# A change to a kernel

A Trainium2 kernel in raw Bass. Each change is traced through the code before it is run; then its result is given, and at the end why.

## The inputs

From the reference program:

~~~python
D_MODEL = 1024
BATCH = 1
SEQ = 256
DEPTH = 2
D_MIX = D_MODEL
DIFF_HEADS = 4
DIFF_QK_DIM = D_MIX // 16
DIFF_V_DIM = 2 * DIFF_QK_DIM
RET_HEADS = 4
RET_K_DIM = D_MIX // 16
RET_V_DIM = D_MIX // 8
D_FF = ((8 * D_MODEL // 3 + 255) // 256) * 256
Q_BLOCK = 128
RET_CHUNK = 128
NORM_EPS = 1e-6
HALF_STEP = 0.5
LAMBDA_INIT_STD = 0.1
DIFF_QK_W = DIFF_HEADS * 2 * DIFF_QK_DIM
DIFF_V_W = DIFF_HEADS * DIFF_V_DIM
RET_QK_W = RET_HEADS * RET_K_DIM
RET_V_W = RET_HEADS * RET_V_DIM
IN_COLS = 2 * DIFF_QK_W + DIFF_V_W + 2 * RET_QK_W + 2 * RET_V_W
OUT_ROWS = DIFF_V_W + RET_V_W
kernel_name = 'hymba_diffattn_retention_macaron'
_drawn_inputs = setup_inputs
def setup_inputs(seed: int = 0) -> dict:
    key = jax.random.key(seed)
    ks = jax.random.split(key, 20)
    f32 = jnp.float32
    def normal(k, shape, scale):
        return jax.random.normal(k, shape, f32) * scale
    def gain(k, shape):
        return 1.0 + 0.02 * jax.random.normal(k, shape, f32)
    return {
        'x': normal(ks[0], (BATCH, SEQ, D_MODEL), 1.0),
        'norm_ffn1': gain(ks[1], (DEPTH, D_MODEL)),
        'w1_gate': normal(ks[2], (DEPTH, D_MODEL, D_FF), D_MODEL ** -0.5),
        'w1_up': normal(ks[3], (DEPTH, D_MODEL, D_FF), D_MODEL ** -0.5),
        'w1_down': normal(ks[4], (DEPTH, D_FF, D_MODEL), D_FF ** -0.5),
        'norm_mix': gain(ks[5], (DEPTH, D_MODEL)),
        'w_in': normal(ks[6], (DEPTH, D_MODEL, IN_COLS), D_MODEL ** -0.5),
        'lambda_q1': normal(ks[7], (DEPTH, DIFF_QK_DIM), LAMBDA_INIT_STD),
        'lambda_k1': normal(ks[8], (DEPTH, DIFF_QK_DIM), LAMBDA_INIT_STD),
        'lambda_q2': normal(ks[9], (DEPTH, DIFF_QK_DIM), LAMBDA_INIT_STD),
        'lambda_k2': normal(ks[10], (DEPTH, DIFF_QK_DIM), LAMBDA_INIT_STD),
        'diff_subln': gain(ks[11], (DEPTH, DIFF_V_DIM)),
        'w_out': normal(ks[12], (DEPTH, OUT_ROWS, D_MODEL), OUT_ROWS ** -0.5),
        'norm_ffn2': gain(ks[13], (DEPTH, D_MODEL)),
        'w2_gate': normal(ks[14], (DEPTH, D_MODEL, D_FF), D_MODEL ** -0.5),
        'w2_up': normal(ks[15], (DEPTH, D_MODEL, D_FF), D_MODEL ** -0.5),
        'w2_down': normal(ks[16], (DEPTH, D_FF, D_MODEL), D_FF ** -0.5),
        'norm_final': gain(ks[17], (D_MODEL,)),
    }
def setup_inputs(seed=0):
    import zlib
    import numpy as np
    out = dict(_drawn_inputs(seed))
    spreads = {}
    factors = {'norm_ffn1': 3.58,
     'lambda_q2': 4.459,
     'diff_subln': 13.26,
     'norm_ffn2': 5.569,
     'norm_final': 8.251}
    for name, (base, spread) in spreads.items():
        noise = np.random.default_rng([zlib.crc32(name.encode()), seed]).standard_normal(out[name].shape)
        drawn = base * np.exp(spread * noise) if base else spread * noise
        out[name] = __import__('jax').numpy.asarray(drawn.astype(out[name].dtype))
    for name, factor in factors.items():
        out[name] = (out[name] * factor).astype(out[name].dtype)
    return out
~~~

## The kernel

This version passes the check below. Parts that the changes do not touch are left out, as marked.

~~~python
from contextlib import ExitStack
import numpy as np
import concourse.bass as bass
from concourse import mybir
F32 = mybir.dt.float32
F32R = mybir.dt.float32r
BF16 = mybir.dt.bfloat16
U16 = mybir.dt.uint16
ALU = mybir.AluOpType
ACT = mybir.ActivationFunctionType
P = 128
D, SEQ, DEPTH = 1024, 256, 2
TT = SEQ // P
KT = D // P
# ... lines 15 to 17 left out
HEADS = 4
# ... lines 19 to 23 left out
PIECE = 2048
RAW, SLOTS = 3, 6
AHEAD = 2
FFN_PIECES = 3 * STEPS
# ... lines 28 to 33 stand in the diff
LOOPED = (STEPS - 5) // 2
W0 = 2 * (PROJ - 1) + 4
SLOPES = [2.0 ** (-8.0 * (h + 1) / HEADS) for h in range(HEADS)]
LOG_DECAY = [float(np.log(1.0 - 2.0 ** (-5.0 - h))) for h in range(HEADS)]
# ... lines 38 to 40 left out
def build(nc, x_in, norm_ffn1, w1_gate, w1_up, w1_down, norm_mix, w_in, lam_q1, lam_k1, lam_q2, lam_k2,
          subln, w_out, norm_ffn2, w2_gate, w2_up, w2_down, norm_final, out):
    ctx = ExitStack()
    with ctx:
        def sb(name, shape, dt=F32):
            return ctx.enter_context(nc.sbuf_tensor(name, shape, dt))
        def sem(name):
            return ctx.enter_context(nc.semaphore(name))
# ... lines 49 to 52 left out
        wide = sb("wide", [P, TT, D])
        xT_hi = sb("xT_hi", [P, KT, SEQ], F32R)
        xT_lo = sb("xT_lo", [P, KT, SEQ], F32R)
        aT_hi = sb("aT_hi", [P, 4, SEQ], F32R)
        aT_lo = sb("aT_lo", [P, 4, SEQ], F32R)
        gT = sb("gT", [P, 3 * DEPTH * KT])
        hid = sb("hid", [P, 1024])
        silu_g = hid[:, 0:512].rearrange("p (t n) -> p t n", t=TT)
        hidden = hid[:, 512:1024].rearrange("p (t n) -> p t n", t=TT)
        dv = sb("dv", [P, TT, 512])
        rqk = sb("rqk", [P, TT, 512])
        rv = sb("rv", [P, TT, 512])
        gate = sb("gate", [P, TT, 512])
        qT = sb("qT", [P, HEADS, SEQ])
        kT = sb("kT", [P, HEADS, SEQ])
        rT = sb("rT", [P, 4, SEQ])
# ... lines 69 to 78 stand in the diff
        lams = qT[:, 0:2, :].rearrange("p a (b n) -> p (a b) n", b=2)
        gsub2 = sb("gsub2", [P, DEPTH, V])
        gsub = sb("gsub", [P, V])
        st = sb("st", [P, 64])
# ... lines 83 to 93 left out
        dq_dk = wide
        gain_rows = rv[0:3 * DEPTH * KT, 0, 0:P]
        gain = gate[:, :, :].rearrange("p t n -> p (t n)")
        def z(h, c, a, b):
            o = ((h % 2) * 2 + c) * 384
            return wide[:, :, :].rearrange("p t n -> p (t n)")[:, o + a:o + b]
        def probsT(h, a, b):
# ... lines 101 to 111 stand in the diff
        acc = [ctx.enter_context(nc.psum_tensor(f"acc{i}", [P, 512], F32)) for i in range(4)]
        gu = [ctx.enter_context(nc.psum_tensor(f"gu{i}", [P, 512], F32)) for i in range(2)]
        tp = [ctx.enter_context(nc.psum_tensor(f"tp{i}", [P, 512], F32)) for i in range(2)]
        raw_loaded = [sem(f"raw_loaded{i}") for i in range(RAW)]
        x_loaded = [sem(f"x_loaded{i}") for i in range(TT)]
        x_half_loaded = [sem(f"x_half_loaded{i}") for i in range(TT)]
        gains_loaded, gT_psum, gT_done = sem("gains_loaded"), sem("gT_psum"), sem("gT_done")
        half_loaded = [sem(f"half_loaded{i}") for i in range(AHEAD)]
        hi_half, lo_half = sem("hi_half"), sem("lo_half")
        lam_sums = sem("lam_sums")
        lam_loaded, gain_loaded, out_stored = (sem(n) for n in ("lam_loaded", "gain_loaded", "out_stored"))
        consts_made, pool_steps, decay_exp, lam_steps, lam_exped = (sem(n) for n in ("consts_made", "pool_steps", "decay_exp", "lam_steps", "lam_exped"))
        hi_done = sem("hi_done")
        lo_done = sem("lo_done")
        slot_free = sem("slot_free")
        acc_ready, x_new, xg_done, sq_done, rstd_done, xT_psum, xT_hi_done, xT_lo_done = (
            sem(n) for n in ("acc_ready", "x_new", "xg_done", "sq_done", "rstd_done", "xT_psum", "xT_hi_done", "xT_lo_done"))
        rstd_tmp, normed, x_first_hi, half_sq_done, eps_added = sem("rstd_tmp"), sem("normed"), sem("x_first_hi"), sem("half_sq_done"), sem("eps_added")
        gu_ready, silu_done, hidden_done, aT_read = (sem(n) for n in ("gu_ready", "silu_done", "hidden_done", "aT_read"))
        blocks_done, rows_out, rows_in, dT_hi_done, dT_lo_done = (sem(n) for n in ("blocks_done", "rows_out", "rows_in", "dT_hi_done", "dT_lo_done"))
# ... lines 132 to 144 stand in the diff
        end_sq_done, end_steps, end_summed, end_rstd_done, end_scaled = (sem(n) for n in ("end_sq_done", "end_steps", "end_summed", "end_rstd_done", "end_scaled"))
        mT_psum, mT_hi_done, mT_lo_done = sem("mT_psum"), sem("mT_hi_done"), sem("mT_lo_done")
        layer_vals, scores_seen = sem("layer_vals"), sem("scores_seen")
# ... lines 148 to 150 left out
        def _(sp):
# ... lines 152 to 156 left out
            def load(layer, it, pos, srcs, n=PIECE):
                sp.wait_ge(lo_done, LP * layer + SLOTS * it + pos + 1)
                dst = raw[:, pos % RAW, 0:n]
                for half, src in enumerate(srcs):
                    if len(srcs[0].shape) == 3 and srcs[0].shape[1] == 4:
                        d = dst.rearrange("p (k g n) -> p k g n", k=4, g=2)[:, :, half, :]
                    else:
                        d = dst[:, half * n // 2:(half + 1) * n // 2]
                        if len(src.shape) == 3:
                            d = d.rearrange("p (k n) -> p k n", k=src.shape[1])
                    sp.dma_start(d, src).then_inc(raw_loaded[pos % RAW], 16)
            def ffn(layer, base, wg, wu, wd):
# ... lines 169 to 173 left out
                def load_first():
                    for pos in range(AHEAD):
                        sp.wait_ge(lo_done, LP * layer + pos + 1)
                        for part, loaded in enumerate((half_loaded, raw_loaded)):
                            dst = raw[:, pos, part * 1024:(part + 1) * 1024].rearrange("p (k g n) -> p k g n", k=2, g=2)
                            for g, w in enumerate((wg, wu)):
                                rows = slice(pos * 512 + part * 256, pos * 512 + (part + 1) * 256)
                                sp.dma_start(dst[:, :, g, :], w[layer, rows, 0:CH].rearrange("(k p) n -> p k n", p=P)).then_inc(loaded[pos], 16)
# ... lines 182 to 204 left out
            for layer in range(DEPTH):
                ffn(layer, 0, w1_gate, w1_up, w1_down)
                for c in range(PROJ):
                    parts = 2 if c < PROJ - 1 else 4
# ... lines 209 to 220 stand in the diff
                sp.wait_ge(normed, i + 1)
                sp.dma_start(out[0, tt * P:(tt + 1) * P, cols], x[:, tt, cols]).then_inc(out_stored, 16)
            sp.wait_ge(out_stored, 16 * 2 * TT)
        @block.gpsimd
        def _(pool):
# ... lines 226 to 229 left out
                nc.gpsimd.tensor_tensor(rstd[:, tt:tt + 1], tmp[:, tt:tt + 1], neg_half[:, 0:1], ALU.pow).then_inc(rstd_done, 1)
            def head_factor(layer, i, when, count, done):
# ... lines 232 to 238 stand in the diff
            pool.wait_ge(pool_steps, 2)
            nc.gpsimd.affine_select(out=ident[:, :], in_=ident[:, :], compare_op=ALU.not_equal, fill=1.0, base=0,
                                    pattern=[[-1, P]], channel_multiplier=1).then_inc(consts_made, 1)
            nc.gpsimd.iota(decay[:, :, :], pattern=[[0, HEADS], [1, SEQ]], base=0, channel_multiplier=-1,
# ... lines 243 to 245 left out
            nc.gpsimd.affine_select(out=decay[:, :, :], in_=decay[:, :, :], compare_op=ALU.is_ge, fill=FAR, base=0,
                                    pattern=[[0, HEADS], [1, SEQ]], channel_multiplier=-1).then_inc(pool_steps, 1)
# ... lines 248 to 254 left out
            pool.wait_ge(pool_steps, 6 + HEADS + DEPTH)
            nc.gpsimd.affine_select(out=bias8[:, :, :], in_=bias8[:, :, :], compare_op=ALU.is_ge, fill=MASKED, base=P,
                                    pattern=[[0, HEADS], [-1, SEQ]], channel_multiplier=1).then_inc(consts_made, 1)
# ... lines 258 to 275 left out
            for i in range(6):
                n = QK >> (i + 1)
                dst = dots[:, :, :, 0:n] if n > 1 else lam_dot.rearrange("p (l m n) -> p m l n", m=2, n=1)
                pool.wait_ge(lam_sums, i + 1)
                nc.gpsimd.tensor_tensor(dst, dots[:, :, :, 0:n], dots[:, :, :, n:2 * n], ALU.add).then_inc(lam_sums, 1)
            for l in range(DEPTH):
                nc.gpsimd.tensor_scalar(gsub2[:, l, :], gsub2[:, l, :], 1.0 - LAM_INIT[l], None, ALU.mult).then_inc(lam_sums, 1)
# ... lines 283 to 292 stand in the diff
                if layer:
                    for tt in range(TT):
                        entry(3 * layer, tt)
                mixer_and_ffn2_entry(layer)
                if layer == DEPTH - 1:
                    pool.wait_ge(ro_done, TT * DEPTH)
# ... lines 299 to 308 left out
        def _(act):
            def split_hi(layer, pos, it=0, n=PIECE):
                act.wait_ge(raw_loaded[pos % RAW], 32 * (LP // RAW * layer + 2 * it + pos // RAW + 1))
                act.wait_ge(slot_free, LP * layer + SLOTS * it + pos + 1)
                nc.scalar.activation(w_hi[:, pos % SLOTS, 0:n], raw[:, pos % RAW, 0:n], ACT.Copy).then_inc(hi_done, 1)
            def first_half_hi(layer, pos):
# ... lines 315 to 317 left out
                nc.scalar.activation(w_hi[:, pos % SLOTS, 0:1024], raw[:, pos % RAW, 0:1024], ACT.Copy).then_inc(hi_half, 1)
# ... lines 319 to 324 left out
            def ahead(layer, pos, some=range(AHEAD)):
                for p_ in some:
                    if pos % LP:
                        split_hi(layer, pos + p_)
                    else:
                        split_first_hi(layer, pos + p_)
# ... lines 331 to 350 left out
            def ffn(layer, f, base):
# ... lines 352 to 362 left out
                def send(m, par):
                    act.wait_ge(blocks_done, 2 * m + 2)
                    act.dma_start(bounce[par, :, :, :], blocks[par][:, :, :, :, :].rearrange("p q t k n -> p q (t k n)")).then_inc(rows_out, 16)
                def fetch(m, par, guard=True):
                    act.wait_ge(rows_out, 16 * m + 16)
                    if guard:
                        act.wait_ge(dT_lo_done, 2 * m)
                    for q in range(4):
                        act.dma_start(hidT[32 * q:32 * q + 32, :, :, :, :].rearrange("c b t k n -> c b (t k n)"),
                                      bounce[par, :, q, :].rearrange("(b c) n -> c b n", b=4)).then_inc(rows_in, 16)
# ... lines 373 to 435 left out
            def head_squares(n, src, done):
                dst, half = h_ssq[:, 4 * n:4 * n + 4], n % 2
                for i in range(4):
                    ins = nc.scalar.activation(junk[:, (4 * half + i) * P:(4 * half + i + 1) * P], src[:, i * P:(i + 1) * P], ACT.Square, accum_out=dst[:, i:i + 1])
                ins.then_inc(done, 1)
            def mixer(layer):
                def read_proj(c, tt, dst, func=ACT.Copy):
                    if tt == 0:
                        act.wait_ge(proj_ready, PROJ * layer + c + 1)
                    else:
                        act.wait_ge(slot_free, SLOTS + LP * layer + MIX0 + (2 * c + 2 if c < PROJ - 1 else W0))
                    nc.scalar.activation(dst, gu[tt][:, :], func, scale=rstd[:, tt:tt + 1]).then_inc(proj_read, 1)
                def exps(h):
                    act.wait_ge(negmax_done, HEADS * layer + h + 1)
                    for t, (a, b) in enumerate(((0, 256), (256, 384))):
                        for c in range(2):
                            i = (h % 2) * 4 + 2 * t + c
# ... lines 453 to 480 stand in the diff
                read_proj(0, 0, dq_dk[:, 0, 0:512])
                prep(4)
                send(0, q_out)
                read_proj(0, 1, dq_dk[:, 1, 0:512])
                prep(5)
# ... lines 486 to 536 stand in the diff
            act.wait_ge(pool_steps, 5)
            for h in range(HEADS):
                nc.scalar.activation(decay[:, h, :], decay[:, h, :], ACT.Exp, bias=log_scale, scale=LOG_DECAY[h]).then_inc(decay_exp, 1)
            def first_x_hi(tt, half, bank):
# ... lines 541 to 588 left out
        def _(dve):
# ... lines 590 to 601 left out
            def ahead(layer, pos, some=range(AHEAD)):
                for p_ in some:
                    if pos % LP:
                        split_lo(layer, pos + p_)
                    else:
                        split_first_lo(layer, pos + p_)
# ... lines 608 to 639 left out
            def ffn(layer, f, base):
# ... lines 641 to 649 left out
                def to_blocks(e, m, par, tt, guard=True):
                    dve.wait_ge(hidden_done, e + tt + 1)
                    if guard:
                        dve.wait_ge(rows_out, 16 * m - 16)
                    nc.vector.transpose(blocks[par][:, :, tt, :, :].rearrange("p q k n -> p k q n"),
                                        hidden[:, tt, :].rearrange("p (k q n) -> p k q n", k=2, q=4)).then_inc(blocks_done, 1)
# ... lines 656 to 711 left out
            def mixer(layer):
                def prep(pos, n=PIECE):
                    split_lo(layer, MIX0 + pos, 0, n)
# ... lines 715 to 728 stand in the diff
                    dve.wait_ge(consts_made, 2)
                    for t, (a, b) in enumerate(((0, 256), (256, 384))):
# ... lines 731 to 737 left out
                    dve.wait_ge(max_done, 4 * (HEADS * layer + h + 1))
                    nc.vector.tensor_scalar(nmx[:, hs], mx[:, hs], -1.0, None, ALU.mult).then_inc(negmax_done, 1)
                def probs(h):
# ... lines 741 to 751 left out
                    for t, (a, b) in enumerate(((0, 256), (256, 384))):
                        i = (h % 2) * 4 + 2 * t + 1
                        dve.wait_ge(probs_part, 2 * g + t + 1)
                        nc.vector.scalar_tensor_tensor(z(h, 0, a, b), z(h, 1, a, b), rec[:, i:i + 1], z(h, 0, a, b),
                                                       ALU.mult, ALU.add).then_inc(probs_done, 1)
                def diff_norm(pair, src):
                    dve.wait_ge(o_rstd_done, 2 * layer + pair + 1)
                    for t in range(TT):
                        for hh in range(2):
                            i = 2 * t + hh
                            ins = nc.vector.scalar_tensor_tensor(
                                dv[:, t, (2 * pair + hh) * V:(2 * pair + hh + 1) * V], src[:, i * V:(i + 1) * V],
                                h_rstd[:, 4 * pair + i:4 * pair + i + 1], gsub[:, :], ALU.mult, ALU.mult)
                    ins.then_inc(o_done, 1)
                def mixed_lo(n, dst, hi, src):
                    dve.wait_ge(mT_hi_done, 4 * layer + n + 1)
                    lo_of(dst, src[:, :].rearrange("p (k n) -> p k n", k=4), hi, mT_lo_done)
                prep(2)
                prep(3)
                to_blocks(0, 1, dq_dk[:, 0, 0:512])
# ... lines 772 to 785 stand in the diff
                                        ALU.subtract).then_inc(layer_vals, 1)
# ... lines 787 to 832 stand in the diff
            dve.wait_ge(xT_psum, 1)
            nc.vector.tensor_tensor(xT_hi[:, 0:4, 0:P], tp[0][:, :].rearrange("p (k n) -> p k n", k=4),
                                    gT[:, 0:4].unsqueeze(2).broadcast_to([P, 4, P]), ALU.mult).then_inc(x_first_hi, 1)
            def first_x_lo(tt, half, bank, when, count):
# ... lines 837 to 878 left out
        def _(pe):
# ... lines 880 to 923 left out
            def project(layer, it, tt, pos, n_pieces, ready, hook=None, entry=None, halved=False, bank=None):
                kk = KT // n_pieces
                for h in range(n_pieces):
# ... lines 927 to 943 left out
                    for k in range(2 if tt == 0 and halved and h == 0 else 0, kk):
# ... lines 945 to 949 left out
                        if hook and kt == KT // 2:
                            hook()
                        cs, ts = slice(k * 512, (k + 1) * 512), slice(tt * P, (tt + 1) * P)
                        ins = three((bank or gu[tt])[:, :], xT_hi[:, kt, ts], xT_lo[:, kt, ts], w_hi[:, slot, cs], w_lo[:, slot, cs],
                                    kt == 0, kt == KT - 1)
                    if tt == 1:
# ... lines 956 to 966 stand in the diff
                                    w_hi[:, slot, cs], w_lo[:, slot, cs], first and k == 0, last and k == 1)
                    if (tt, half) == (1, 1):
                        ins.then_inc(slot_free, 1)
                    elif last:
                        ins.then_inc(acc_ready, 1)
                return ins
            def ffn(layer, f, base):
# ... lines 974 to 976 left out
                def up(e, it, pos, tt, par, hook=None, guard=True, entry=None):
                    bank = (gu, tp)[par][tt]
# ... lines 979 to 1039 left out
            def mixer(layer):
                q = 3 * layer + 1
                n_read = 2 * PROJ * layer
                def block_of(c, tt, hook=None):
                    if c:
                        pe.wait_ge(proj_read, n_read + 2 * c - 1 + tt)
                    project(layer, 0, tt, MIX0 + 2 * c, 2 if c < PROJ - 1 else 4, proj_ready, hook, None if c else q)
                def transposes(dst, srcs, done):
                    for i, src in enumerate(srcs):
                        ins = nc.tensor.transpose(dst[:, i * P:(i + 1) * P], src, ident[:, :])
                    ins.then_inc(done, 1)
                def four(src):
                    return [src[:, i * P:(i + 1) * P] for i in range(4)]
                def scores(h):
                    for a, b, qt in ((0, SEQ, 1), (SEQ, 384, 0)):
                        for c in range(2):
                            rows = slice(c * QK, (c + 1) * QK)
# ... lines 1057 to 1065 stand in the diff
                            ins = nc.tensor.matmul(cols, blk, vt, start=i == 0, stop=i == len(pairs) - 1)
                    ins.then_inc(done, 1)
                def diff_out(pair, bank):
                    todo = []
                    for t in range(TT):
                        for hh in range(2):
                            h = 2 * pair + hh
                            vs = slice(h * V, (h + 1) * V)
                            pairs = [(probsT(h, 256, 384), dv[:, 0, vs])] if t == 0 else \
# ... lines 1075 to 1120 stand in the diff
                        vs = slice(h * V, (h + 1) * V)
                        pairs = [(retT(h, 0, 128), rv[:, 0, vs])] if t == 0 else \
# ... lines 1123 to 1146 stand in the diff
                    nc.tensor.transpose(gu[1][:, 0:P], ident[:, :], ident[:, :])
            pe.wait_ge(consts_made, 1)
# ... lines 1149 to 1151 left out
            nc.tensor.transpose(gu[0][:, 0:n], gain_rows, ident[0:n, 0:n]).then_inc(gT_psum, 1)
# ... lines 1153 to 1181 left out
~~~

## The check

Each version is built for the chip and then run in the instruction-level simulator with its race detector on. The run must end, and the outputs must be finite and agree with the reference within bounds. A version can fail by a data race, a semaphore race, a deadlock, NaN or inf, wrong values, a read of memory that it has not written, or a refusal by the build. The simulator fills memory that was never written with NaN and refuses most reads of bytes that still belong to an earlier tile.

## Change 1, to the kernel above

~~~diff
--- before.py
+++ after.py
@@ -28,6 +28,8 @@
 PROJ = 6
 MIX_PIECES = 2 * (PROJ - 1) + 4 + 4
 MIX0 = FFN_PIECES
+BLOCK_COLS = (0, 1, 3, 4, 5, 2)
+OUT_ROWS = (2, 3, 0, 1)
 FFN2 = MIX0 + MIX_PIECES
 LP = FFN2 + FFN_PIECES
 assert LP % SLOTS == 0 and STEPS % 2 == 1
@@ -69,10 +71,12 @@
         bias8 = sb("bias8", [P, HEADS, SEQ])
         decay = sb("decay", [P, HEADS, SEQ])
         ident = sb("ident", [P, P])
+        probs_back = sb("probs_back", [P, 768])
         blocks = [kT[:, 2 * i:2 * i + 2, :].rearrange("p a n -> p (a n)").rearrange("p (q t k n) -> p q t k n", q=4, t=TT, k=2) for i in range(2)]
         hidT = qT[:, 2:4, :].rearrange("p a n -> p (a n)").rearrange("p (b t k n) -> p b t k n", b=4, t=TT, k=2)
         bounce = nc.dram_tensor("bounce", (2, P, 4, TT * 64), F32).ap()
-        turn_bounce = nc.dram_tensor("turn_bounce", (3, P, 4, P), F32).ap()
+        turn_bounce = nc.dram_tensor("turn_bounce", (6, P, 4, P), F32).ap()
+        probs_bounce = nc.dram_tensor("probs_bounce", (2, P, 4, 192), F32).ap()
         last_blocks = kT[:, 0:2, :].rearrange("p a n -> p (a n)").rearrange("p (t q k n) -> p t q k n", t=TT, q=4, k=2)
         last_hidT = kT[:, 2:4, :].rearrange("p a n -> p (a n)").rearrange("p (b t k n) -> p b t k n", b=4, t=TT, k=2)
         last_bounce = nc.dram_tensor("last_bounce", (TT, P, 4, 64), F32).ap()
@@ -101,11 +105,14 @@
             t = (qT, kT)[h % 2]
             return t[:, 2 * (h // 2):2 * (h // 2) + 2, :].rearrange("p a n -> p (a n)")[:, a:b]
         def turn_blocks(n):
-            t = (rv[:, 0, :], rv[:, 1, :], hid[:, 0:512])[n]
+            t = (rv[:, 0, :], rv[:, 1, :], dv[:, 0, :], dv[:, 1, :], wide[:, 1, 0:512], wide[:, 1, 512:1024])[n]
             return t.rearrange("p (q i n) -> p q i n", q=4, i=4)
         def turn_back(n):
-            t = (rqk[:, 0, :], rqk[:, 1, :], hid[:, 512:1024])[n]
+            t = gate[:, n, :] if n < 2 else hid[:, n % 2 * 512:(n % 2 + 1) * 512]
             return t.rearrange("p (b i n) -> p b i n", b=4, i=4)
+        def probs_blocks(pair):
+            t = (rqk, dv)[pair]
+            return t[:, :, :].rearrange("p t n -> p (t n)")[:, 0:768].rearrange("p (q h i n) -> p q h i n", q=4, h=2, i=3)
         def retT(h, a, b):
             t = hid[:, :] if h < 2 else rqk[:, :, :].rearrange("p t n -> p (t n)")
             return t[:, (h % 2) * 384 + a:(h % 2) * 384 + b]
@@ -132,13 +139,14 @@
         last_blocks_done, hT_hi_done, hT_lo_done = (sem(n) for n in ("last_blocks_done", "hT_hi_done", "hT_lo_done"))
         last_out, last_in = [sem(f"last_out{i}") for i in range(TT)], [sem(f"last_in{i}") for i in range(TT)]
         proj_ready, proj_read = sem("proj_ready"), sem("proj_read")
-        qkT_psum, qkT_done = sem("qkT_psum"), sem("qkT_done")
-        qr_blocks, q_out, r_out, q_in, r_in, q_turned, r_turned = (
-            sem(n) for n in ("qr_blocks", "q_out", "r_out", "q_in", "r_in", "q_turned", "r_turned"))
+        turned_blocks, probs_blocked = sem("turned_blocks"), sem("probs_blocked")
+        q_out, k_out, q_in, k_in, r_in, p_out, p_in = (sem(n) for n in ("q_out", "k_out", "q_in", "k_in", "r_in", "p_out", "p_in"))
+        r_out = [sem(f"r_out{i}") for i in range(TT)]
+        q_turned, k_turned, r_turned = (sem(n) for n in ("q_turned", "k_turned", "r_turned"))
         scores_ready, max_done, negmax_done, exp_done, rec_steps, probs_part, probs_done = (
             sem(n) for n in ("scores_ready", "max_done", "negmax_done", "exp_done", "rec_steps", "probs_part", "probs_done"))
-        probsT_psum, probsT_done, pv_ready, o_sq_done, o_rstd_done, o_done = (
-            sem(n) for n in ("probsT_psum", "probsT_done", "pv_ready", "o_sq_done", "o_rstd_done", "o_done"))
+        probsT_done, pv_ready, o_sq_done, o_rstd_done, o_done = (
+            sem(n) for n in ("probsT_done", "pv_ready", "o_sq_done", "o_rstd_done", "o_done"))
         ret_ready, retT_done, ro_ready, ro_sq_done, ro_rstd_done, ro_done = (
             sem(n) for n in ("ret_ready", "retT_done", "ro_ready", "ro_sq_done", "ro_rstd_done", "ro_done"))
         head_tmp = sem("head_tmp")
@@ -209,12 +217,12 @@
                     kk = KT // parts
                     for h in range(parts):
                         srcs = [w_in[layer, (h * kk + g * kk // 2) * P:(h * kk + (g + 1) * kk // 2) * P,
-                                     c * 512:(c + 1) * 512] for g in range(2)]
+                                     BLOCK_COLS[c] * 512:(BLOCK_COLS[c] + 1) * 512] for g in range(2)]
                         if kk == 4:
                             srcs = [s.rearrange("(k p) n -> p k n", p=P) for s in srcs]
                         load(layer, 0, MIX0 + 2 * c + h, srcs, kk * 512)
-                for w in range(4):
-                    load(layer, 0, MIX0 + W0 + w, [w_out[layer, (2 * w + k) * P:(2 * w + k + 1) * P, :] for k in range(2)])
+                for i, w in enumerate(OUT_ROWS):
+                    load(layer, 0, MIX0 + W0 + i, [w_out[layer, (2 * w + k) * P:(2 * w + k + 1) * P, :] for k in range(2)])
                 ffn(layer, FFN2, w2_gate, w2_up, w2_down)
             for i in range(2 * TT - 1):
                 tt, cols = i // 2, slice(i % 2 * 512, (i % 2 + 1) * 512)
@@ -232,7 +240,7 @@
                 fs = slice(4 * i, 4 * i + 4)
                 pool.wait_ge(when, count)
                 nc.gpsimd.tensor_scalar(h_tmp[:, fs], h_ssq[:, fs], 1.0 / V, EPS, ALU.mult, ALU.add).then_inc(head_tmp, 1)
-                pool.wait_ge(head_tmp, 4 * layer + i + 1)
+                pool.wait_ge(head_tmp, 4 * layer + (i + 2) % 4 + 1)
                 nc.gpsimd.tensor_tensor(h_rstd[:, fs], h_tmp[:, fs], neg_half, ALU.pow).then_inc(done, 1)
             nc.gpsimd.memset(ident[:, :], 0.0).then_inc(pool_steps, 1)
             nc.gpsimd.memset(neg_half, -0.5).then_inc(pool_steps, 1)
@@ -283,10 +291,10 @@
             def mixer_and_ffn2_entry(layer):
                 for tt in range(TT):
                     entry(3 * layer + 1, tt)
+                for tt in range(TT):
+                    head_factor(layer, 2 + tt, ro_sq_done, 2 * layer + tt + 1, ro_rstd_done)
                 for pair in range(2):
                     head_factor(layer, pair, o_sq_done, 2 * layer + pair + 1, o_rstd_done)
-                for tt in range(TT):
-                    head_factor(layer, 2 + tt, ro_sq_done, 2 * layer + tt + 1, ro_rstd_done)
                 for tt in range(TT):
                     entry(3 * layer + 2, tt)
             for layer in range(DEPTH):
@@ -453,28 +461,33 @@
                             ins = nc.scalar.activation(z(h, c, a, b), z(h, c, a, b), ACT.Exp, bias=nmx[:, i:i + 1],
                                                        accum_out=sums[:, i:i + 1])
                     ins.then_inc(exp_done, 1)
+                def send_probs(pair):
+                    act.wait_ge(probs_blocked, 4 * layer + 2 * pair + 2)
+                    act.dma_start(probs_bounce[pair, :, :, :].rearrange("p q n -> p (q n)"),
+                                  probs_blocks(pair).rearrange("p q h i n -> p (q h i n)")).then_inc(p_out, 16)
+                def fetch_probs(pair):
+                    act.wait_ge(p_out, 16 * (2 * layer + pair + 1))
+                    act.wait_ge(probsT_done, HEADS * layer + 2 * pair)
+                    for q in range(4):
+                        act.dma_start(probs_back[32 * q:32 * q + 32, :].rearrange("c (b n) -> c b n", b=4),
+                                      probs_bounce[pair, :, q, :].rearrange("(b c) n -> c b n", b=4)).then_inc(p_in, 16)
                 def read_probsT(h):
-                    act.wait_ge(probsT_psum, HEADS * layer + h + 1)
-                    nc.scalar.activation(probsT(h, 0, 384), tp[h % 2][:, 0:384], ACT.Copy).then_inc(probsT_done, 1)
+                    act.wait_ge(p_in, 64 * (2 * layer + h // 2 + 1))
+                    nc.scalar.activation(probsT(h, 0, 384).rearrange("p (i b n) -> p i b n", i=3, b=4),
+                                         probs_back[:, :].rearrange("p (b h i n) -> p h i b n", b=4, h=2, i=3)[:, h % 2, :, :, :], ACT.Copy).then_inc(probsT_done, 1)
                 def mixed_hi(n, dst, src):
                     act.wait_ge(mT_psum, 4 * layer + n + 1)
                     nc.scalar.activation(dst, src[:, :].rearrange("p (k n) -> p k n", k=4), ACT.Copy).then_inc(mT_hi_done, 1)
                 def prep(pos, n=PIECE):
                     split_hi(layer, MIX0 + pos, 0, n)
                 def send(n, done):
-                    act.wait_ge(qr_blocks, 3 * layer + n + 1)
+                    act.wait_ge(turned_blocks, 6 * layer + n + 1)
                     act.dma_start(turn_bounce[n, :, :, :].rearrange("p q n -> p (q n)"),
                                   turn_blocks(n).rearrange("p q i n -> p (q i n)")).then_inc(done, 16)
-                def fetch_q():
-                    act.wait_ge(q_out, 32 * (layer + 1))
+                def fetch(n, back, done):
                     for q in range(4):
-                        act.dma_start(rqk[32 * q:32 * q + 32, :, :].rearrange("c t n -> c (t n)").rearrange("c (b n) -> c b n", n=P),
-                                      turn_bounce[0:2, :, q, :].rearrange("t (b c) n -> c (t b) n", b=4)).then_inc(q_in, 16)
-                def fetch_r():
-                    act.wait_ge(r_out, 16 * (layer + 1))
-                    for q in range(4):
-                        act.dma_start(turn_back(2)[32 * q:32 * q + 32, :, :, :].rearrange("c b i n -> c b (i n)"),
-                                      turn_bounce[2, :, q, :].rearrange("(b c) n -> c b n", b=4)).then_inc(r_in, 16)
+                        act.dma_start(back[32 * q:32 * q + 32, :].rearrange("c (b n) -> c b n", n=P),
+                                      turn_bounce[n:n + 2, :, q, :].rearrange("t (b c) n -> c (t b) n", b=4)).then_inc(done, 16)
                 act.wait_ge(rstd_done, TT * (3 * layer + 1) + TT)
                 prep(2)
                 prep(3)
@@ -486,51 +499,66 @@
                 send(1, q_out)
                 read_proj(1, 0, dq_dk[:, 0, 512:1024])
                 prep(6)
+                send(2, k_out)
                 read_proj(1, 1, dq_dk[:, 1, 512:1024])
-                fetch_q()
+                act.wait_ge(q_out, 32 * (layer + 1))
+                fetch(0, gate[:, :, :].rearrange("p t n -> p (t n)"), q_in)
                 prep(7)
-                read_proj(2, 0, dv[:, 0, :])
+                send(3, k_out)
+                read_proj(2, 0, rqk[:, 0, :])
                 prep(8)
-                read_proj(2, 1, dv[:, 1, :])
+                send(4, r_out[0])
+                act.wait_ge(k_out, 32 * (layer + 1))
+                fetch(2, hid, k_in)
+                read_proj(2, 1, rqk[:, 1, :])
+                prep(9)
+                send(5, r_out[1])
+                read_proj(3, 0, rv[:, 0, :])
                 act.wait_ge(lam_sums, 7)
                 own = bass.ds(2 * layer, 2)
                 nc.scalar.activation(lam_exp[:, own], lam_dot[:, own], ACT.Exp).then_inc(lam_exped, 1)
-                for tt in range(TT):
-                    prep(9 + tt, PIECE if tt == 0 else PIECE // 2)
-                    exps(tt)
-                    if tt:
-                        send(2, r_out)
-                    read_proj(3, tt, rqk[:, tt, :])
+                prep(10, PIECE // 2)
+                for tt in range(TT):
+                    act.wait_ge(r_out[tt], 16 * (layer + 1))
+                act.wait_ge(k_turned, 2 * (layer + 1))
+                fetch(4, hid, r_in)
+                exps(0)
+                exps(1)
+                read_proj(3, 1, rv[:, 1, :])
+                prep(11, PIECE // 2)
+                send_probs(0)
+                prep(12, PIECE // 2)
+                exps(2)
+                exps(3)
+                fetch_probs(0)
+                read_proj(4, 0, gate[:, 0, :], ACT.Silu)
+                read_proj(4, 1, gate[:, 1, :], ACT.Silu)
+                prep(13, PIECE // 2)
                 read_probsT(0)
                 read_probsT(1)
                 for tt in range(TT):
-                    prep(11 + tt, PIECE // 2)
-                    if tt == 0:
-                        fetch_r()
-                    read_proj(4, tt, rv[:, tt, :])
-                    exps(2 + tt)
-                prep(13, PIECE // 2)
-                act.wait_ge(pv_ready, 2 * layer + 1)
-                head_squares(0, gu[1], o_sq_done)
-                read_probsT(2)
-                prep(14)
-                read_probsT(3)
-                read_proj(5, 0, gate[:, 0, :], ACT.Silu)
-                act.wait_ge(pv_ready, 2 * layer + 2)
-                head_squares(1, acc[0], o_sq_done)
-                for tt in range(TT):
-                    act.wait_ge(o_rstd_done, 2 * layer + tt + 1)
                     act.wait_ge(ro_ready, 2 * layer + tt + 1)
                     head_squares(2 + tt, tp[tt], ro_sq_done)
+                send_probs(1)
+                prep(14)
+                fetch_probs(1)
+                read_proj(5, 0, dv[:, 0, :])
                 prep(15)
                 for tt in range(TT):
-                    mixed_hi(tt, aT_hi[:, :, tt * P:(tt + 1) * P], acc[2 + tt])
-                read_proj(5, 1, gate[:, 1, :], ACT.Silu)
+                    mixed_hi(tt, aT_hi[:, :, tt * P:(tt + 1) * P], tp[tt])
+                read_probsT(2)
+                read_probsT(3)
+                read_proj(5, 1, dv[:, 1, :])
+                for tt in range(TT):
+                    act.wait_ge(ro_rstd_done, 2 * layer + tt + 1)
+                    act.wait_ge(pv_ready, 2 * layer + tt + 1)
+                    head_squares(tt, gu[tt], o_sq_done)
                 prep(16)
                 prep(17)
                 mixed_hi(2, xT_hi[:, 4:8, 0:P], tp[0])
-                ahead(layer, FFN2)
+                ahead(layer, FFN2, [0])
                 mixed_hi(3, xT_hi[:, 4:8, P:SEQ], tp[1])
+                ahead(layer, FFN2, [1])
             for i, norm in enumerate((norm_ffn1, norm_mix, norm_ffn2)):
                 act.dma_start(gain_rows[i * DEPTH * KT:(i + 1) * DEPTH * KT, :],
                               norm.rearrange("l (k p) -> (l k) p", p=P)).then_inc(gains_loaded, 16)
@@ -715,14 +743,15 @@
                 def to_blocks(n, read, src):
                     dve.wait_ge(proj_read, 2 * PROJ * layer + read)
                     nc.vector.transpose(turn_blocks(n).rearrange("p q i n -> p i q n"),
-                                        src.rearrange("p (i q n) -> p i q n", i=4, q=4)).then_inc(qr_blocks, 1)
+                                        src.rearrange("p (i q n) -> p i q n", i=4, q=4)).then_inc(turned_blocks, 1)
                 def turned(n, landed, dst, done):
                     dve.wait_ge(landed, 64 * layer + 64)
                     nc.vector.tensor_copy(dst.rearrange("p i (b n) -> p i b n", b=4),
                                           turn_back(n).rearrange("p b i n -> p i b n")).then_inc(done, 1)
-                def read_qkT(n, bank, dst):
-                    dve.wait_ge(qkT_psum, 3 * layer + n + 1)
-                    nc.vector.tensor_copy(dst, tp[bank][:, :].rearrange("p (k n) -> p k n", k=4)).then_inc(qkT_done, 1)
+                def probs_to_blocks(h):
+                    dve.wait_ge(probs_done, 2 * (HEADS * layer + h) + 2)
+                    nc.vector.transpose(probs_blocks(h // 2)[:, :, h % 2, :, :].rearrange("p q i n -> p i q n"),
+                                        z(h, 0, 0, 384).rearrange("p (i q n) -> p i q n", i=3, q=4)).then_inc(probs_blocked, 1)
                 def biased_max(h):
                     dve.wait_ge(scores_ready, HEADS * layer + h + 1)
                     dve.sem_inc(scores_seen, 1)
@@ -772,14 +801,20 @@
                 prep(4)
                 to_blocks(1, 2, dq_dk[:, 1, 0:512])
                 prep(5)
+                to_blocks(2, 3, dq_dk[:, 0, 512:1024])
                 prep(6)
+                to_blocks(3, 4, dq_dk[:, 1, 512:1024])
                 prep(7)
-                read_qkT(0, 0, kT[:, :, 0:P])
+                to_blocks(4, 5, rqk[:, 0, :])
                 for tt in range(TT):
                     turned(tt, q_in, qT[:, :, tt * P:(tt + 1) * P], q_turned)
-                read_qkT(1, 1, kT[:, :, P:SEQ])
                 prep(8)
+                to_blocks(5, 6, rqk[:, 1, :])
+                for tt in range(TT):
+                    turned(2 + tt, k_in, kT[:, :, tt * P:(tt + 1) * P], k_turned)
+                prep(9)
                 biased_max(0)
+                dve.wait_ge(r_out[0], 16 * (layer + 1))
                 biased_max(1)
                 dve.wait_ge(lam_exped, layer + 1)
                 nc.vector.tensor_tensor(neg_lam, lam_exp[:, bass.ds(2 * layer + 1, 1)], lam_exp[:, bass.ds(2 * layer, 1)],
@@ -787,46 +822,46 @@
                 dve.wait_ge(layer_vals, 3 * layer + 2)
                 nc.vector.tensor_tensor(neg_lam, neg_lam, neg_init[:, bass.ds(layer, 1)], ALU.add).then_inc(layer_vals, 1)
                 dve.wait_ge(layer_vals, 3 * layer + 3)
-                for tt in range(TT):
-                    if tt:
-                        to_blocks(2, 7, rqk[:, 0, :])
-                    prep(9 + tt, PIECE if tt == 0 else PIECE // 2)
-                    probs(tt)
+                prep(10, PIECE // 2)
+                for h in (0, 1):
+                    probs(h)
+                    probs_to_blocks(h)
                 for h in (2, 3):
-                    dve.wait_ge(probsT_psum, HEADS * layer + h - 1)
                     biased_max(h)
+                for tt in range(TT):
+                    turned(4 + tt, r_in, rT[:, :, tt * P:(tt + 1) * P], r_turned)
                 prep(11, PIECE // 2)
-                read_qkT(2, 1, rT[:, :, P:SEQ])
-                turned(2, r_in, rT[:, :, 0:P], r_turned)
-                probs(2)
-                prep(12, PIECE // 2)
-                probs(3)
                 dve.wait_ge(decay_exp, HEADS)
+                dve.wait_ge(p_out, 16 * (2 * layer + 1))
                 for h in range(HEADS):
                     dve.wait_ge(ret_ready, HEADS * layer + h + 1)
                     nc.vector.tensor_tensor(retT(h, 0, SEQ), acc[h][:, 0:SEQ], decay[:, h, :], ALU.mult)
                     nc.vector.tensor_tensor(retT(h, SEQ, 384), acc[h][:, SEQ:384], decay[:, h, 0:P], ALU.mult).then_inc(retT_done, 1)
+                prep(12, PIECE // 2)
+                for h in (2, 3):
+                    probs(h)
+                    probs_to_blocks(h)
                 prep(13, PIECE // 2)
-                diff_norm(0, gu[1])
-                prep(14)
-                diff_norm(1, acc[0])
-                for tt in range(TT):
-                    mixed_lo(tt, aT_lo[:, :, tt * P:(tt + 1) * P], aT_hi[:, :, tt * P:(tt + 1) * P], acc[2 + tt])
-                    if tt == 0:
-                        prep(15)
+                dve.wait_ge(ro_ready, 2 * layer + 2)
                 for tt in range(TT):
                     dve.wait_ge(ro_rstd_done, 2 * layer + tt + 1)
-                    dve.wait_ge(proj_read, 2 * PROJ * layer + 2 * PROJ - 1 + tt)
+                    dve.wait_ge(proj_read, 2 * PROJ * layer + 9 + tt)
                     for h in range(HEADS):
                         vs = slice(h * V, (h + 1) * V)
                         ins = nc.vector.scalar_tensor_tensor(rv[:, tt, vs], tp[tt][:, vs], h_rstd[:, 8 + 4 * tt + h:9 + 4 * tt + h],
                                                              gate[:, tt, vs], ALU.mult, ALU.mult)
                     ins.then_inc(ro_done, 1)
+                prep(14)
+                for tt in range(TT):
+                    mixed_lo(tt, aT_lo[:, :, tt * P:(tt + 1) * P], aT_hi[:, :, tt * P:(tt + 1) * P], tp[tt])
+                prep(15)
                 prep(16)
+                for pair in range(2):
+                    diff_norm(pair, gu[pair])
+                mixed_lo(2, xT_lo[:, 4:8, 0:P], xT_hi[:, 4:8, 0:P], tp[0])
                 prep(17)
-                mixed_lo(2, xT_lo[:, 4:8, 0:P], xT_hi[:, 4:8, 0:P], tp[0])
+                mixed_lo(3, xT_lo[:, 4:8, P:SEQ], xT_hi[:, 4:8, P:SEQ], tp[1])
                 ahead(layer, FFN2)
-                mixed_lo(3, xT_lo[:, 4:8, P:SEQ], xT_hi[:, 4:8, P:SEQ], tp[1])
             dve.wait_ge(gT_psum, 1)
             nc.vector.tensor_copy(gT[:, :], gu[0][:, 0:3 * DEPTH * KT]).then_inc(gT_done, 1)
             dve.wait_ge(gT_done, 1)
@@ -956,11 +991,13 @@
                         ins.then_inc(slot_free, 1)
                 if tt == 0:
                     ins.then_inc(ready, 1)
-            def add_rows(layer, it, tt, pos, src_hi, src_lo, k0, first=False, last=False):
+            def add_rows(layer, it, tt, pos, src_hi, src_lo, k0, first=False, last=False, hook=None):
                 if tt == 0:
                     piece_ready(layer, pos, it)
                 slot = pos % SLOTS
                 for half in range(2):
+                    if hook and half:
+                        hook()
                     for k in range(2):
                         cs, ts = slice(k * D + half * 512, k * D + (half + 1) * 512), slice(tt * P, (tt + 1) * P)
                         ins = three(acc[2 * tt + half][:, :], src_hi[:, k0 + k, ts], src_lo[:, k0 + k, ts],
@@ -1057,9 +1094,6 @@
                             ins = nc.tensor.matmul(acc[2 * (h % 2) + c][:, a:b], qT[rows, h, qt * P:(qt + 1) * P],
                                                    kT[rows, h, 0:b - a], start=True, stop=True)
                     ins.then_inc(scores_ready, 1)
-                def transpose_probs(h):
-                    pe.wait_ge(probs_done, 2 * (HEADS * layer + h) + 2)
-                    transposes(tp[h % 2], [z(h, 0, i * P, (i + 1) * P) for i in range(3)], probsT_psum)
                 def causal(dst, done):
                     for cols, pairs in dst:
                         for i, (blk, vt) in enumerate(pairs):
@@ -1075,46 +1109,31 @@
                                 [(probsT(h, 0, 128), dv[:, 0, vs]), (probsT(h, 128, 256), dv[:, 1, vs])]
                             todo.append((bank[:, (2 * t + hh) * V:(2 * t + hh + 1) * V], pairs))
                     causal(todo, pv_ready)
-                def k_T(tt):
-                    pe.wait_ge(proj_read, n_read + 3 + tt)
-                    transposes(tp[tt], four(dq_dk[:, tt, 512:1024]), qkT_psum)
                 block_of(0, 0, lambda: enter_T(q, 1))
                 block_of(0, 1)
-                block_of(1, 0)
-                block_of(1, 1)
-                for tt in range(TT):
-                    block_of(2, tt, lambda: k_T(tt))
+                for c in (1, 2):
+                    block_of(c, 0)
+                    block_of(c, 1)
+                block_of(3, 0)
                 pe.wait_ge(q_turned, 2 * layer + 2)
-                pe.wait_ge(qkT_done, 3 * layer + 2)
+                pe.wait_ge(k_turned, 2 * layer + 2)
                 scores(0)
                 scores(1)
-                block_of(3, 0)
                 block_of(3, 1)
-                transpose_probs(0)
-                transpose_probs(1)
                 for h in (2, 3):
                     pe.wait_ge(negmax_done, HEADS * layer + h - 1)
                     scores(h)
                 block_of(4, 0)
-                pe.wait_ge(proj_read, n_read + 8)
-                pe.wait_ge(probsT_done, HEADS * layer + 2)
-                transposes(tp[1], four(rqk[:, 1, :]), qkT_psum)
-                block_of(4, 1)
-                pe.wait_ge(r_turned, layer + 1)
-                pe.wait_ge(qkT_done, 3 * layer + 3)
+                pe.wait_ge(r_turned, 2 * layer + 2)
                 pe.wait_ge(negmax_done, HEADS * layer + 4)
                 for h in range(HEADS):
                     rows = slice((h % 2) * QK, (h % 2 + 1) * QK)
                     nc.tensor.matmul(acc[h][:, 0:SEQ], rT[rows, 2 + h // 2, 0:P], rT[rows, h // 2, :], start=True, stop=True)
                     nc.tensor.matmul(acc[h][:, SEQ:384], rT[rows, 2 + h // 2, P:SEQ], rT[rows, h // 2, P:SEQ],
                                      start=True, stop=True).then_inc(ret_ready, 1)
-                pe.wait_ge(proj_read, n_read + 10)
-                diff_out(0, gu[1])
-                transpose_probs(2)
-                block_of(5, 0, lambda: transpose_probs(3))
-                pe.wait_ge(probsT_done, HEADS * layer + 4)
+                block_of(4, 1)
+                pe.wait_ge(proj_read, n_read + 8)
                 pe.wait_ge(retT_done, HEADS * layer + 4)
-                diff_out(1, acc[0])
                 for t in range(TT):
                     todo = []
                     for h in range(HEADS):
@@ -1123,24 +1142,32 @@
                             [(retT(h, 128, 256), rv[:, 0, vs]), (retT(h, 256, 384), rv[:, 1, vs])]
                         todo.append((tp[t][:, vs], pairs))
                     causal(todo, ro_ready)
-                pe.wait_ge(o_done, 2 * layer + 1)
-                def diff_T():
+                block_of(5, 0)
+                def ro_T():
+                    for tt in range(TT):
+                        pe.wait_ge(ro_done, 2 * layer + tt + 1)
+                        transposes(tp[tt], four(rv[:, tt, :]), mT_psum)
+                def diff_T(tt):
                     pe.wait_ge(o_done, 2 * layer + 2)
-                    for tt in range(TT):
-                        transposes(acc[2 + tt], four(dv[:, tt, :]), mT_psum)
-                block_of(5, 1, diff_T)
-                for tt in range(TT):
-                    pe.wait_ge(mT_lo_done, 4 * layer + tt + 1)
+                    transposes(tp[tt], four(dv[:, tt, :]), mT_psum)
+                block_of(5, 1, ro_T)
+                pe.wait_ge(mT_lo_done, 4 * layer + 1)
+                add_rows(layer, 0, 0, MIX0 + W0, aT_hi, aT_lo, 0, first=True)
+                pe.wait_ge(proj_read, n_read + 12)
+                for pair in range(2):
+                    pe.wait_ge(probsT_done, HEADS * layer + 2 * pair + 2)
+                    diff_out(pair, gu[pair])
+                pe.wait_ge(mT_lo_done, 4 * layer + 2)
+                add_rows(layer, 0, 1, MIX0 + W0, aT_hi, aT_lo, 0, first=True)
+                add_rows(layer, 0, 0, MIX0 + W0 + 1, aT_hi, aT_lo, 2)
+                diff_T(0)
+                add_rows(layer, 0, 1, MIX0 + W0 + 1, aT_hi, aT_lo, 2, hook=lambda: diff_T(1))
+                for tt in range(TT):
+                    pe.wait_ge(mT_lo_done, 4 * layer + tt + 3)
                     for w in range(2):
-                        add_rows(layer, 0, tt, MIX0 + W0 + w, aT_hi, aT_lo, 2 * w, first=w == 0)
-                    pe.wait_ge(ro_done, 2 * layer + tt + 1)
-                    transposes(tp[tt], four(rv[:, tt, :]), mT_psum)
-                for tt in range(TT):
-                    pe.wait_ge(mT_lo_done, 4 * layer + tt + 3)
-                    for w in (2, 3):
-                        if tt and w == 3:
+                        if tt and w:
                             enter_T(q + 1, 0)
-                        add_rows(layer, 0, tt, MIX0 + W0 + w, xT_hi, xT_lo, 2 * w, last=w == 3)
+                        add_rows(layer, 0, tt, MIX0 + W0 + 2 + w, xT_hi, xT_lo, 4 + 2 * w, last=w == 1)
             pe.sem_inc(slot_free, SLOTS)
             def warm(n):
                 for _ in range(n):
~~~

### Trace

1. Hunks, in the order of the diff.
- `BLOCK_COLS`, `OUT_ROWS`: order of the six projections (q, k, rqk, rv, gate, dv) and of the `w_out` pieces.
- `probs_back` [P,768]; `turn_bounce` grows to 6; `probs_bounce` is new.
- `turn_blocks`/`turn_back`: rv, dv, upper half of `wide`; gate, hid. `probs_blocks`: rqk, dv.
- Semaphores: 5 go, 9 come.
- SP: permuted weight slices.
- Pool: ret factors before diff factors, `head_tmp` index permuted.
- ACT: `send_probs`, `fetch_probs`, `read_probsT` from SBUF; new mixer order.
- DVE: `probs_to_blocks`; new mixer order.
- PE: no q/k/probs transposes; ret rows go through aT, diff rows through xT; hooks.

2. Numbering. `proj_read` runs (0,0)=1 … (2,0)=5, (2,1)=6, (3,1)=8, (4,0)=9, (5,1)=12. `to_blocks(2,3)`, `(3,4)`, `(4,5)`, `(5,6)` match. The ret norm waits for `9 + tt`, which is the gate read. Piece W0 takes `w_out` rows 512 to 767 and W0+1 the next 256, both against aT (ret). The diff rows use `4 + 2 * w` of xT with rows 0 to 511. Values agree.

3. `head_tmp`: pool issues i=2,3,0,1; `(i + 2) % 4 + 1` gives 1,2,3,4.

4. Probs turn. DVE transpose gives partition 32b+n, column (q,h,i,c) from partition 32b+c, column (i,q,n). Bounce rows hold 4*192=768. The fetch puts b outside (h i n) on partitions 32q+c. `read_probsT` picks h and orders i,b,n, so column i*128+32b+n is the query. Block 2 is the t=0 block, as `diff_out` reads it. The index path is exact.

5. Does z overwrite blocks being sent? z(0) is flat 0..768 of `wide`, z(1) is 768..1536. `turn_blocks(4)` is 1024..1536, `turn_blocks(5)` 1536..2048. `biased_max(1)` comes after `dve.wait_ge(r_out[0], 16 * (layer + 1))`. z(0) covers q and k data that only DVE transposes read, and `biased_max(0)` waits for `scores_ready`, which PE raises after its waits on `q_turned` and `k_turned`. Slot 5 is untouched by z and `r_out[1]` is waited on by ACT.

6. hid: `fetch(2, hid, k_in)`, then `fetch(4, hid, r_in)` behind `k_turned, 2 * (layer + 1)`. retT(0) and (1) are written on DVE behind `ret_ready`, which follows `r_turned`. The first fetch follows `k_out`, hence DVE's to_blocks, which follow the FFN's transposes of hidden.

7. rqk: projections 2 are read by to_blocks(4), (5); then probs blocks 0,1 overwrite behind `scores_ready`, which follows `k_turned`; retT(2), (3) wait `p_out, 16 * (2 * layer + 1)`. At layer 1 that is 48, and the fourth send cannot be issued before DVE passes to probs(2), (3). No partial count can stand in for it.

8. dv: blocks 2,3 leave under `k_out`; probs blocks of pair 1 come after `k_in` was seen by DVE. `read_proj(5, 0, dv…)` follows `fetch_probs(1)`, which waits for `p_out`. `diff_norm` writes only after `pv_ready` of its pair; the other pair reads other columns.

9. rv and gate: `read_proj(3, 0, rv…)` follows the wait `q_out, 32 * (layer + 1)`. gate is overwritten by Silu after `k_turned`, which DVE raises after `q_turned`. The ret norm, which writes over rv, waits for both `ro_ready`.

10. `probs_back`: the second fetch waits `probsT_done, HEADS * layer + 2`, the two reads of pair 0. `p_in` gets 64 per pair; pair 1 is issued only after 64*(2*layer+1) was reached, so counts do not mix. probsT(0) lands on qT heads 0,1 after exps(1), hence after scores(0), (1).

11. PSUM. scores(2) waits for negmax of head 0; the ret scores wait `negmax_done … + 4`; `add_rows` starts acc after `retT_done … + 4`. tp[t]: ro sums, squares (ACT), norm (DVE), `ro_done`, then ro_T. diff_T(0) follows `mT_lo_done` +1 and +2, so both readers are out. gu[pair] is written after `proj_read` 12; its norm ends in `o_done`, for which diff_T waits before any FFN2 matmul. ro_T sits inside gu[1]'s accumulation but writes tp banks only. enter_T(q+1,0) comes after `mT_lo_done` +4.

12. Does anything lock up? ACT prep(8) needs piece 2 free, i.e. block_of(1,1), which needs `proj_read` 2. send(4) needs to_blocks(4) with `proj_read` 5, read just before. PE reaches block_of(3,0) with pieces 6,7 ready, then needs `k_turned`, fed by fetch(2) already issued. biased_max(0), (1) follow, and exps(0) waits only on r_out and k_turned. DVE prep(10) follows lam_exped, raised before ACT prep(10).

13. Middle and end: DVE turned(4) needs the fetch issued before exps(0). DVE `p_out` needs send_probs(0), before which stands prep(11) (piece 5 free from block_of(2,1)) and read_proj(3,1), and block_of(3,1) needs only read 6. ACT read_proj(4,1) needs block_of(4,1), behind `r_turned` and read 8. ACT `ro_ready` needs retT, already passed by DVE. Mixed reads need ro_T, which needs prep(13) and the norms. DVE prep(16) waits for ACT after head_squares; those need diff_out, which needs piece 14, read 12 and probsT, all earlier. diff_T needs diff_norm after prep(16). ACT prep(17) needs piece 11, freed by block_of(5,1). Layer 1 has the same counts shifted.

14. SBUF. x, raw, w_hi and w_lo stand in unseen lines; at shapes inferred from their use they take 8192+24576+98304=131072. Shown before: wide 8192, xT 16384, aT 8192, gT 192, hid 4096, dv/rqk/rv/gate 16384, qT/kT/rT 12288, bias8/decay 8192, ident 512, gsub2/gsub/st 1792. The sum is 207296; with 3072 it is 210368. The Trainium skill's SBUF page gives about 208 KiB usable, 212992. That leaves about 2,460 bytes for buffers in left-out lines, such as `junk`, whose definition is left out. An fp32 buffer of its own (4096) would not fit; a bf16 one (2048) or an alias would. Nothing printed decides this.

15. `junk` reuse: head_squares(0) takes the half that head_squares(2) wrote; ACT waits for `ro_rstd_done` of that tt first. If junk aliases aT, the later squares would hurt; its place is not shown.

16. Operands: fetch and send use ACT's DMA queue with DRAM and SBUF only; `read_probsT` has three free dims, and its partitions start at 0. DRAM bounce reuse in layer 1 follows the `q_in`, `k_in`, `r_in` and `p_in` waits of layer 0.

17. Weighing: every printed reuse has a line that closes it. The riskiest new access is z(1) over `turn_blocks(4)`, closed by the `r_out[0]` wait. The remaining doubt is space and the place of `junk`. The forecast is that the version passes.

Verdict before the run: it passes the check (chance of passing: 80 in 100).

### Result

The version passed the check. It also gave the right result on a Trainium2 chip.

## Why change 1 passed

A near version failed with a data race:

~~~text
RaceCondition: Single-core race (core 0)
WRITE(rv) without proper synchronization with prior op READ(rv) which is PE instruction #1118, but this WRITE is only synchronized with PE instructions through #1117.
Prior Instruction I-4917 :  PE Matmult out=[dt.float32@tp1_set:[[512, 128], [1, 128]]] in=[dt.float32@rv_set:[[1024, 128], [1, 128]], dt.float32@hid_set+128:[[1024, 128], [1, 128]]] start_tensor_calc=True stop_tensor_calc=False tile_size=(128, 128) tile_position=(0, 0) 
[cut]
~~~

From that version to this one:

~~~diff
--- before.py
+++ after.py
@@ -843,4 +843,5 @@
                     probs_to_blocks(h)
                 prep(13, PIECE // 2)
+                dve.wait_ge(ro_ready, 2 * layer + 2)
                 for tt in range(TT):
                     dve.wait_ge(ro_rstd_done, 2 * layer + tt + 1)
~~~

The easiest break is the ret norm's write over rv. For `tt` = 0, DVE writes `rv[:, 0, vs]`. PE reads those bytes for t = 0 and again for t = 1, through `(retT(h, 128, 256), rv[:, 0, vs])`. The wait `ro_rstd_done, 2 * layer + tt + 1` at `tt` = 0 goes back only to the first `ro_ready`, raised at the end of the t = 0 group. The added `dve.wait_ge(ro_ready, 2 * layer + 2)` holds DVE until the t = 1 group has also finished.

The near version lacks only that line. Its message names the write to `rv` and the read by PE #1118: output `tp1`, operands `rv` at offset 0 and `hid` + 128, start set. That is the first t = 1 matmul, h = 0, with `retT(0, 128, 256)`. Synchronization through #1117 fits the end of t = 0.

The kernel before the change needed no such line. DVE first ran `mixed_lo` for both `tt`, which wait on `mT_hi_done`. Those follow PE transposes issued inside `block_of(5, 1, diff_T)`, after both ret groups. The Trainium skill's TensorE page says matmuls complete in program order. The change moved the norm ahead of any such wait. The ordering rule comes from the code and the message.

The trace in hindsight. The forecast was right. Step 9 decides it: "waits for both `ro_ready`" is the line whose absence raced, though the step does not say that t = 1 also reads `rv[:, 0, vs]`. Step 17 ranks z(1) over `turn_blocks(4)` as riskiest; the near run points to `rv`.

Step 12 is false in "exps(0) waits only on r_out and k_turned": `exps` itself also has `act.wait_ge(negmax_done, HEADS * layer + h + 1)`, which is 1 for head 0 in layer 0. DVE raises it in `biased_max(0)`, so there is no cycle.

The space sum in step 14 recounts to 207296, 210368 and about 2,460 left, on shapes inferred from left-out lines. Steps 14 and 15 leave `junk` open; the passing build settles the space, and the clean check shows no harmful alias.

To carry over. When a write over a matmul operand is moved earlier, list every later matmul group that reads the same rows, and check that the writer waits for the last of them, not only for the group whose result it consumes.
